# A change to a kernel

A Trainium2 kernel in raw Bass. Each change is traced through the code before it is run; then its result is given, and at the end why.

## The inputs

From the reference program:

~~~python
D_MODEL = 1024
BATCH = 1
SEQ = 256
DEPTH = 2
DN_ALPHA = (2.0 * DEPTH) ** 0.25
DN_BETA = (8.0 * DEPTH) ** -0.25
LN_EPS = 1e-5
RWKV_WIDTH = D_MODEL // 2
RWKV_HEAD = 64
RWKV_HEADS = RWKV_WIDTH // RWKV_HEAD
RWKV_W_RANK = 64
RWKV_A_RANK = 64
RWKV_G_RANK = 128
RWKV_GN_EPS = 1e-5 * RWKV_HEAD
RWKV_COLS = 3 * RWKV_WIDTH + RWKV_W_RANK + RWKV_A_RANK + RWKV_G_RANK
MLSTM_WIDTH = D_MODEL // 2
MLSTM_HEAD = 128
MLSTM_HEADS = MLSTM_WIDTH // MLSTM_HEAD
MLSTM_CONV = 4
MLSTM_CHUNK = 64
MLSTM_COLS = 4 * MLSTM_WIDTH + 2 * MLSTM_HEADS
FOX_HEAD = 64
FOX_HEADS = D_MODEL // FOX_HEAD
FOX_WIDTH = FOX_HEADS * FOX_HEAD
FOX_QBLOCK = 128
FOX_COLS = 4 * FOX_WIDTH + FOX_HEADS
PEER_HEADS = 8
PEER_NKEYS = 128
PEER_EXPERTS = PEER_NKEYS * PEER_NKEYS
PEER_TOPK = 16
PEER_DKEY = 256
PEER_DHALF = PEER_DKEY // 2
PEER_TOKBLOCK = 128
kernel_name = 'hybrid_rwkv7_mlstm_fox_peer'
~~~

The reference program's inputs, by name, type and shape:

~~~text
x: float32 [1, 256, 1024]
l0_w_in: float32 [1024, 3848]
l0_rwkv_mu: float32 [1792]
l0_rwkv_w0: float32 [512]
l0_rwkv_w_up: float32 [64, 512]
l0_rwkv_a0: float32 [512]
l0_rwkv_a_up: float32 [64, 512]
l0_rwkv_g_up: float32 [128, 512]
l0_rwkv_k_k: float32 [512]
l0_rwkv_k_a: float32 [512]
l0_rwkv_r_k: float32 [8, 64]
l0_rwkv_ln_g: float32 [8, 64]
l0_rwkv_ln_b: float32 [8, 64]
l0_mlstm_conv_w: float32 [4, 1024]
l0_mlstm_conv_b: float32 [1024]
l0_mlstm_ig_b: float32 [4]
l0_mlstm_fg_b: float32 [4]
l0_mlstm_hn_g: float32 [4, 128]
l0_mlstm_hn_b: float32 [4, 128]
l0_w_out: float32 [1024, 1024]
l0_ln1_g: float32 [1024]
l0_ln1_b: float32 [1024]
l0_peer_wq: float32 [1024, 2048]
l0_peer_k1: float32 [8, 128, 128]
l0_peer_k2: float32 [8, 128, 128]
l0_peer_u: float32 [16384, 1024]
l0_peer_v: float32 [16384, 1024]
l0_ln2_g: float32 [1024]
l0_ln2_b: float32 [1024]
l1_w_in: float32 [1024, 4112]
l1_fox_qn_g: float32 [16, 64]
l1_fox_kn_g: float32 [16, 64]
l1_fox_f_b: float32 [16]
l1_w_out: float32 [1024, 1024]
l1_ln1_g: float32 [1024]
l1_ln1_b: float32 [1024]
l1_peer_wq: float32 [1024, 2048]
l1_peer_k1: float32 [8, 128, 128]
l1_peer_k2: float32 [8, 128, 128]
l1_peer_u: float32 [16384, 1024]
l1_peer_v: float32 [16384, 1024]
l1_ln2_g: float32 [1024]
l1_ln2_b: float32 [1024]
~~~

## The kernel

This version passes the check below. Parts that the changes do not touch are left out, as marked.

~~~python
from contextlib import ExitStack
import concourse.bass as bass
from concourse import mybir
F32 = mybir.dt.float32
U32 = mybir.dt.uint32
ALU = mybir.AluOpType
ACT = mybir.ActivationFunctionType
AX_X = mybir.AxisListType.X
P = 128
D = 1024
SEQ = 256
NB = SEQ // P
# ... lines 13 to 15 left out
RW = 512
RH, RN = 8, 64
RT = RW // P
CH = 64
NCH = SEQ // CH
RWKV_COLS = 3 * RW + 64 + 64 + 128
MW = 512
MH, MN = 4, 128
# ... lines 24 to 33 left out
DVE_ROWS = SLOTS - PE_ROWS
STRIP = 256
WRING = 3
BIG = 3.0e38
# ... lines 38 to 41 left out
def parameter_rows():
    rows, at = {}, 0
# ... lines 44 to 46 left out
        rows[name] = (at, n)
        at += n
    return rows, at
def attention_plan(b):
    order = []
    for s in range(FH + 3):
        if s < FH:
            order.append(("att", FH * b + s))
        if 2 <= s < FH + 2:
            order.append(("att_turn", FH * b + s - 2))
        if s >= 3 and (s - 3) % 2:
            order.append(("att_out", (FH * b + s - 3) // 2))
    return order
# ... lines 60 to 74 stand in the diff
        if b == 0:
            plan.append(("key_turn", 4))
        plan += [("x_turn", 2), ("fox_qk", 4), ("fox_v", 2), ("fox_og", 2), ("fox_f", 1), ("fox_rms", 4)]
        plan += [(name, 1) for name, _ in attention_plan(b)]
# ... lines 79 to 81 left out
def build(nc, T, out):
    ROWS, NROWS = parameter_rows()
    ctx = ExitStack()
    with ctx:
# ... lines 86 to 88 left out
        def S(name):
            if name not in sems:
                sems[name] = ctx.enter_context(nc.semaphore(name))
            return sems[name]
# ... lines 93 to 103 left out
        def claim(pe, name, k):
            n = ticket[(name, k)]
            if n >= 8:
                before, i = order[n - 8]
                pe.wait_ge(S(before + "_taken"), i + 1)
            return bank(name, k)
        def await_filled(eng, name, k):
            eng.wait_ge(S("banks_filled"), fills[(name, k)])
        def full(eng, name, k):
            await_filled(eng, name, k)
            return bank(name, k)
        ident = sb("ident", [P, P])
        pair_ones = sb("pair_ones", [P, P])
        ones = sb("ones", [P, SEQ])
        score_mask = sb("score_mask", [P, 2, P])
# ... lines 119 to 126 left out
        small = sb("small", [P, 4])
        cexp = sb("cexp", [P, 6])
        def par(name, i=0):
            at, n = ROWS[name]
            return pars[:, at + i:at + i + 1]
# ... lines 132 to 139 left out
        A = sb("arena", [P, ARENA])
        def cut(at, n):
            assert at + n <= ARENA, (at, n)
            return A[:, at:at + n]
# ... lines 144 to 165 left out
        def next_strip(pe):
            n = strip_at[0]
            strip_at[0] += 1
            pe.wait_ge(S(f"strip_loaded{n % WRING}"), 16 * (n // WRING + 1))
            return wring[:, n % WRING]
        prows = cut(24064, P)
        R = cut(0, 14 * SEQ)
        r_all, k_all, v_all = cut(0, 1024), cut(1024, 1024), cut(2048, 1024)
        xwa, xg = cut(3072, SEQ), cut(3328, SEQ)
        waup, gup = cut(3584, RW), cut(4096, RW)
        mq_all, mk_all, mv_all, mo_all = (cut(4608 + 1024 * i, 1024) for i in range(4))
        AR = cut(8704, 2048).rearrange("p (t b two n) -> p t b two n", t=RT, b=NB, two=2)
        beta_all, kappa_all, g_all, bonus_all = (cut(10752 + 1024 * i, 1024) for i in range(4))
        v_tok = cut(14848, 1024).rearrange("p (b c) -> p b c", b=NB)
# ... lines 180 to 182 left out
        SC = cut(15872, 8192).rearrange("p (u f n) -> p u f n", u=16, f=4)
        a_all, logw, cumw, pinv, pprev, pfull, kk_all, tmp = (cut(24064 + 1024 * i, 1024) for i in range(8))
        Dm, DT, Tm, LM = (cut(24064 + 2048 * i, 2048).rearrange("p (u n) -> p u n", u=16) for i in range(4))
# ... lines 186 to 191 stand in the diff
        mr = sb("mrows", [P, 6, SEQ])
        pend = sb("pend", [P, RT, NCH])
        gcol = sb("gcol", [P, 4 * MH])
        stat = sb("stat", [P, 4, 16])
        dcol = sb("dcol", [P, 8])
# ... lines 197 to 231 left out
        RS = cut(30720, 2048).rearrange("p (t n) -> p t n", t=16)
# ... lines 233 to 239 left out
        class Steps:
            def __init__(self, eng, name):
                self.eng, self.sem, self.n = eng, S(name), 0
            def then(self, ins):
                ins.then_inc(self.sem, 1)
                self.n += 1
            def settle(self):
                self.eng.wait_ge(self.sem, self.n)
# ... lines 248 to 250 left out
        def _(sp):
# ... lines 252 to 264 left out
            for name, src in srcs:
                at, n = ROWS[name]
                sp.dma_start(prows[at:at + n, :], R2(src)).then_inc(S("params_loaded"), 16)
            for name, src in (("r_k", "l0_rwkv_r_k"), ("ln_g", "l0_rwkv_ln_g"), ("ln_b", "l0_rwkv_ln_b"),
                              ("qn_g", "l1_fox_qn_g"), ("kn_g", "l1_fox_kn_g")):
                at, n = ROWS[name]
                sp.dma_start(prows[at:at + n, :], T[src].rearrange("(t h) n -> t (h n)", h=2)).then_inc(S("params_loaded"), 16)
            at, n = ROWS["conv_w"]
            sp.dma_start(prows[at:at + n, :], T["l0_mlstm_conv_w"].rearrange("j (t c) -> (j t) c", c=P)).then_inc(S("params_loaded"), 16)
            at, n = ROWS["conv_b"]
            sp.dma_start(prows[at:at + n, :], R2(T["l0_mlstm_conv_b"])).then_inc(S("params_loaded"), 16)
            for name in ("hn_g", "hn_b"):
                at, n = ROWS[name]
                sp.dma_start(prows[at:at + n, :], T["l0_mlstm_" + name]).then_inc(S("params_loaded"), 16)
            sp.wait_ge(S("constants"), 1)
            for i, lo, name, n in ((0, 0, "l0_mlstm_ig_b", MH), (1, 0, "l0_mlstm_fg_b", MH), (2, 0, "l1_fox_f_b", FH),
                                   (2, 64, "l1_fox_f_b", FH)):
                sp.dma_start(small[lo:lo + n, i:i + 1], T[name].rearrange("(h o) -> h o", o=1)).then_inc(S("small_loaded"), 16)
# ... lines 283 to 309 left out
                sp.wait_ge(S("x_normed"), 7 + b)
                sp.dma_start(out[0, b * P:(b + 1) * P, :], xres[:, b, :]).then_inc(S("stored"), 16)
            sp.wait_ge(S("stored"), 16 * NB)
# ... lines 313 to 319 stand in the diff
            st.settle()
            for i, eps in enumerate((LN_EPS, 1e-5 * RN, FN * 1e-6)):
                st.then(pool.memset(cexp[:, 2 + i:3 + i], eps))
            st.then(pool.iota(iota16[:], pattern=[[1, TOPK]], base=0, channel_multiplier=0,
                              allow_small_or_imprecise_dtypes=True))
            st.settle()
# ... lines 326 to 332 stand in the diff
                keep(score_mask[:, i, :], [[1, P]], -1 if i % 2 == 0 else 0, -1)
            keep(causal_st[:, 0:P], [[1, P]], 0, -1)
            keep(causal_st[:, 2 * P:3 * P], [[1, P]], 0, -1)
            keep(causal_ts[:, SEQ:SEQ + P], [[-1, P]], 0, 1, ALU.is_ge, -1e30)
# ... lines 337 to 357 left out
            pool.sem_inc(S("constants"), 1)
# ... lines 359 to 365 left out
            def gathers(b, tab, ring, stage, row, first, turns, slot_free):
                base = staged[0]
                staged[0] += turns * (UNROLL // RING)
                def turn(i):
                    for k in range(UNROLL // RING):
# ... lines 371 to 376 left out
                        pool.wait_ge(S("indices_staged"), i * (UNROLL // RING) + (base + k + 1))
# ... lines 378 to 406 left out
        def _(pe):
            mm, tp = nc.tensor.matmul, nc.tensor.transpose
            filled, nth = [0], {}
            def done(ins, name):
                assert fills[(name, nth.get(name, 0))] == filled[0] + 1
                nth[name] = nth.get(name, 0) + 1
                filled[0] += 1
                ins.then_inc(S("banks_filled"), 1)
            def turn_x(first, b, i):
                for half in range(2):
                    ps = claim(pe, "x_turn", first + half).rearrange("p (k n) -> p k n", k=4)
                    for q in range(4):
                        c = (4 * half + q) * P
                        last = tp(ps[:, q, :], xres[:, b, c:c + P], ident[:])
                    done(last, "x_turn")
            def project(ps, w, c0, cols, tok=slice(0, SEQ)):
                for k in range(KT):
# ... lines 424 to 457 stand in the diff
                            t = 2 * half + q
# ... lines 459 to 469 stand in the diff
                        ps = claim(pe, "token_turn", NB * i + b).rearrange("p (t n) -> p t n", t=RT)
                        for t in range(RT):
                            last = tp(ps[:, t, :], src[:, t * SEQ + b * P:t * SEQ + (b + 1) * P], ident[:])
                        done(last, "token_turn")
# ... lines 474 to 481 left out
                for g in range(4):
                    ps = claim(pe, "ab", g).rearrange("p (u n) -> p u n", u=4)
                    for q in range(4):
                        u = 4 * g + q
                        b, h = UNITS[u]
                        t, lo = h // 2, 64 * (h % 2)
                        c = t * SEQ + b * P
# ... lines 489 to 494 stand in the diff
                    for g in range(4):
                        pe.wait_ge(S("merge_ready"), 4 * i + g + 1)
                        ps = claim(pe, "inv_t", nt).rearrange("p (u n) -> p u n", u=4)
# ... lines 498 to 514 left out
                pe.wait_ge(S("m_rows"), 1)
# ... lines 516 to 526 left out
                for i in range(2):
# ... lines 528 to 532 left out
                    done(last, "mx_row")
                for h in range(MH):
                    ps = claim(pe, "qk", h)
# ... lines 536 to 542 stand in the diff
                        for q in range(2):
                            h = 2 * i + q
# ... lines 545 to 550 left out
                for c in range(NCH):
                    b, lo = c // 2, CH * (c % 2)
                    rows = slice(lo, lo + CH)
# ... lines 554 to 557 left out
                    ps = claim(pe, "seq_u", c)
                    pe.wait_ge(S("seq_x_taken"), c + 1)
                    for h in range(RH):
# ... lines 561 to 569 stand in the diff
                            t, hp = h // 2, 64 * (h % 2)
                            cols = slice(h * RN, (h + 1) * RN)
# ... lines 572 to 577 stand in the diff
                        ps = claim(pe, "y_turn", NB * i + b).rearrange("p (t n) -> p t n", t=RT)
                        for t in range(RT):
                            last = tp(ps[:, t, :], src[:, b * 512 + t * P:b * 512 + (t + 1) * P], ident[:])
# ... lines 581 to 590 left out
            def chunk_rows(c, ps, which, products, name):
                b, lo = c // 2, CH * (c % 2)
                rows = slice(lo, lo + CH)
                def on_state(h, start, stop):
                    hp = 64 * (h % 2)
                    return mm(ps[rows, h * RN:(h + 1) * RN], AR[hp:hp + 64, h // 2, b, which, rows],
                              state[hp:hp + 64, h // 2, :], start=start, stop=stop, skip_group_check=True)
                last_far = max(h for h in range(RH) if 64 * (h % 2) != lo)
                opened = False
                for h in range(RH):
                    near = c > 0 and 64 * (h % 2) == lo
                    if near:
                        on_state(h, not opened, False)
                        opened = True
                    for i, (f, rhs) in enumerate(products):
                        last = mm(ps[rows, h * RN:(h + 1) * RN], SC[rows, UNIT[(b, h)], f, rows],
                                  rhs[rows, h * RN:(h + 1) * RN], start=not opened,
                                  stop=(c == 0 and h == RH - 1 and i == len(products) - 1), skip_group_check=True)
                        opened = True
                if c:
                    last.then_inc(S("row_tile_done"), 1)
                    far_waits[0] += 1
                    pe.wait_ge(S("row_tile_done"), far_waits[0])
                    for h in range(RH):
                        if 64 * (h % 2) != lo:
                            last = on_state(h, False, h == last_far)
                done(last, name)
# ... lines 618 to 671 left out
            def experts(l, b):
                n = 2 * l + b
                ps = [claim(pe, "experts", 2 * n + c) for c in range(2)]
                def rows(i):
                    for s in range(UNROLL):
                        j = s % RING
                        first = isinstance(i, int) and s == 0
                        pe.wait_ge(S("diags_made"), i * UNROLL + (PE_ROWS * n + s + 1))
                        pe.wait_ge(S(f"v_row{j}"), i * (16 * UNROLL // RING) + 16 * (SLOTS // RING * n + s // RING + 1))
                        mm(ps[0], diag[:, s % DIAGS, :], ring_v[:, j, 0:512], start=first, stop=True, skip_group_check=True)
                        mm(ps[1], diag[:, s % DIAGS, :], ring_v[:, j, 512:1024], start=first, stop=True, skip_group_check=True
                           ).then_inc(S("v_rows_done"), 1)
# ... lines 684 to 748 left out
        def _(act):
            st = Steps(act, "scalar_step")
            af = nc.scalar.activation
            def taken(ins, name):
                ins.then_inc(S(name + "_taken"), 1)
            def copy(out_, in_):
                return nc.scalar.copy(out_, in_)
            ZERO, ONE, EPS_LN, EPS_RWKV, EPS_FOX = (cexp[:, i:i + 1] for i in range(5))
            def root(ready, n, ap, bias, scale, sem):
                act.wait_ge(S(ready), n)
                af(ap, ap, ACT.Sqrt, bias=bias, scale=scale).then_inc(S(sem), 1)
            def ln_root(e):
                root("ln_var", e + 1, lnmv[:, NORMS[e][1], 1:2], EPS_LN, 1.0, "ln_std")
            def take_x(first, b):
                for half in range(2):
                    ps = full(act, "x_turn", first + half)
# ... lines 765 to 798 stand in the diff
                        for q in range(2):
                            t = 2 * half + q
                            last = af(dst[:, t * SEQ:(t + 1) * SEQ], ps[:, q * SEQ:(q + 1) * SEQ], ACT.Sigmoid,
                                      bias=par(bias, t), scale=1.0)
                        taken(last, name)
                for half in range(2):
# ... lines 805 to 835 stand in the diff
                root("head_var", 2, stat[:, 1, 0:NB * RH], EPS_RWKV, 1.0 / RN, "head_std")
                for i, (g, bb) in enumerate((("ln_g", "ln_b"), ("hn_g", "hn_b"))):
                    for b in range(NB):
                        ps = full(act, "y_turn", NB * i + b)
                        for t in range(RT):
                            last = af(yT[:, 4 * i + t, b * P:(b + 1) * P], ps[:, t * P:(t + 1) * P], ACT.Identity,
                                      bias=par(bb, t), scale=par(g, t))
# ... lines 843 to 850 stand in the diff
                          "key_turn")
            def peer_scores0():
# ... lines 853 to 869 left out
            def activate(l, b):
# ... lines 871 to 873 left out
                af(g, g, ACT.Exp).then_inc(S("gate_exp"), 1)
                act.wait_ge(S("hidden"), n + 1)
                af(ga[:, b, :], hid[:, b, :], ACT.Gelu).then_inc(S("gelued"), 1)
            def diags(l, b):
                n = 2 * l + b
                act.wait_ge(S("weights"), n + 1)
                with act.Fori(0, PE_ROWS // UNROLL) as i:
                    for k in range(UNROLL // RING):
                        act.wait_ge(S("v_rows_done"), i * UNROLL + (PE_ROWS * n + RING * k + 1))
                        copy(gstage[:, k, :], ga[:, b, bass.ds(i * UNROLL + RING * k, RING)]).then_inc(S("weights_staged"), 1)
# ... lines 884 to 889 left out
            def mixer1(b):
# ... lines 891 to 893 left out
                for i in range(4):
                    dst = qc[:, 4 * i:4 * i + 4, :] if i < 2 else kc[:, 4 * i - 8:4 * i - 4, tok]
# ... lines 896 to 904 left out
                copy(fw[:, :, 64:64 + FH], wring[:, n % WRING, :, 0:FH]).then_inc(S("f_weights"), 1)
# ... lines 906 to 909 left out
                af(fl, fl, ACT.Ln, bias=ONE).then_inc(S("f_log"), 1)
# ... lines 911 to 948 left out
        def _(dve):
            v = nc.vector
            st = Steps(dve, "vector_step")
            tt, ts, stt = v.tensor_tensor, v.tensor_scalar, v.scalar_tensor_tensor
            def go(ins):
                st.then(ins)
                st.settle()
            def taken(ins, name):
                ins.then_inc(S(name + "_taken"), 1)
            def layer_norm(e):
# ... lines 959 to 971 left out
                tt(xres[:, b, :], xres[:, b, :], ln_par[:, 1, :], ALU.add).then_inc(S("x_normed"), 1)
                dve.wait_ge(S("x_normed"), e + 1)
            def head_norm(x, scratch, groups, n, norms, sem):
                g = x.rearrange("p (g n) -> p g n", n=n)
                q = scratch.rearrange("p (g n) -> p g n", n=n)
                mean, ss = stat[:, 0, 0:groups], stat[:, 1, 0:groups]
                wide = lambda s: s.rearrange("p (g o) -> p g o", o=1).to_broadcast([P, groups, n])
                go(v.tensor_reduce(mean, g, AX_X, ALU.add))
                go(ts(mean, mean, 1.0 / n, None, ALU.mult))
                go(tt(g, g, wide(mean), ALU.subtract))
                go(tt(q, g, g, ALU.mult))
                v.tensor_reduce(ss, q, AX_X, ALU.add).then_inc(S("head_var"), 1)
                dve.wait_ge(S("head_std"), norms)
                go(v.reciprocal(ss, ss))
                tt(g, g, wide(ss), ALU.mult).then_inc(S(sem), 1)
            def log_sigmoid(z, t, o, ready, logged, n=1):
# ... lines 988 to 993 stand in the diff
                dve.wait_ge(S("params_taken"), 1)
                st.then(ts(kn8[:], pars[:, ROWS["kn_g"][0]:ROWS["kn_g"][0] + 8], float(FN) ** 0.5, None, ALU.mult))
                ts(one_mu[:], pars[:, 0:14], -1.0, 1.0, ALU.mult, ALU.add).then_inc(S("one_mu"), 1)
                for t in range(14):
                    dve.wait_ge(S("rwkv_scaled"), t + 1)
# ... lines 999 to 1033 stand in the diff
                    ins = v.tensor_tensor_scan(cumw[:, i * CH:(i + 1) * CH], ones[:, 0:CH], logw[:, i * CH:(i + 1) * CH], 0.0,
                                               ALU.mult, ALU.add)
                    if i < RT * NCH - 1:
                        st.then(ins)
                ins.then_inc(S("cum_ready"), 1)
                dve.wait_ge(S("cum_ready"), 1)
                tt(pprev, cumw, logw, ALU.subtract).then_inc(S("cum_ready"), 1)
# ... lines 1041 to 1050 left out
                for t in range(RT):
                    c = slice(t * SEQ, (t + 1) * SEQ)
                    ins = stt(tmp[:, c], r_all[:, c], par("r_k", t), k_all[:, c], ALU.mult, ALU.mult)
                ins.then_inc(S("head_products"), 1)
                dve.wait_ge(S("decays"), 1)
                view = lambda x: x.rearrange("p (t b n) -> p t b n", t=RT, b=NB)
                st.then(v.tensor_copy(pend[:], pfull.rearrange("p (t c n) -> p t c n", t=RT, c=NCH)[:, :, :, CH - 1]))
                st.then(tt(AR[:, :, :, 0, :], view(kk_all), view(pprev), ALU.mult))
                st.then(tt(AR[:, :, :, 1, :], view(r_all), view(pfull), ALU.mult))
# ... lines 1060 to 1065 stand in the diff
                for u in range(16):
                    ps = full(dve, "scores", u).rearrange("p (f n) -> p f n", f=2)
                    taken(tt(SC[:, u, :, :].rearrange("p (f g) n -> p f (g n)", f=2), ps,
# ... lines 1069 to 1084 left out
                for i, m in enumerate(LEVELS):
                    for g in range(4):
# ... lines 1087 to 1089 left out
                        tt(LM[:, us, :], SC[:, us, 0, :], wide(level_mask[:, i + 1, :]), ALU.mult).then_inc(S("merge_ready"), 1)
                    for g in range(4):
                        us = slice(4 * g, 4 * g + 4)
                        for which in ((DT,) if m == LEVELS[-1] else (Dm, DT)):
                            if which is Dm:
                                await_filled(dve, "inv_d", nd + 1)
                            ps = full(dve, "inv_d", nd).rearrange("p (u n) -> p u n", u=4)
                            if i == 0:
                                st.settle()
# ... lines 1099 to 1104 stand in the diff
                    ps = full(dve, "mx_row", i)
                    for q in range(2):
                        h = 2 * i + q
                        st.then(ts(scT[:, h, 0:SEQ], ps[:, q * SEQ:(q + 1) * SEQ], gcol[:, h:h + 1], 0.0, ALU.add, ALU.min))
                        ins = ts(scT[:, h, SEQ:SEQ + P], ps[:, q * SEQ + P:(q + 1) * SEQ], gcol[:, MH + h:MH + h + 1], 0.0,
# ... lines 1110 to 1113 left out
                    dve.wait_ge(S("mx_row_taken"), i + 1)
                    dve.sem_inc(S("mx_clamped"), 2)
                for h in range(MH):
# ... lines 1117 to 1138 stand in the diff
                        ps = full(dve, "seq_s", c).rearrange("p (t n) -> p t n", n=RN)
                        if c == 0:
                            taken(v.tensor_copy(state, ps[:, 0:RT, :]), "seq_s")
                        else:
                            taken(tt(state, state, ps[:, 0:RT, :], ALU.add), "seq_s")
                        dve.wait_ge(S("seq_s_taken"), c + 1)
# ... lines 1145 to 1150 stand in the diff
                dve.wait_ge(S("y_turn_taken"), 2)
                go(tt(yr, yr, bonus_all, ALU.add))
                go(tt(yr, yr, g_all, ALU.mult))
                dve.wait_ge(S("y_turn_taken"), 4)
                ym = cut(9728, 1024)
                tt(ym, ym, mo_all, ALU.mult).then_inc(S("mixed"), 1)
# ... lines 1157 to 1180 left out
            def route(l, b):
# ... lines 1182 to 1210 left out
                tt(g, csc, csc[:, :, 0:1].to_broadcast([P, EH, TOPK]), ALU.subtract).then_inc(S("gate_shifted"), 1)
            def weigh(l, b):
# ... lines 1213 to 1218 left out
                tt(ga[:, b, :], ga[:, b, :], gate[:, b, :], ALU.mult).then_inc(S("weights"), 1)
            def scale_x(l, b):
                for x in halves(b):
                    ts(x, x, ALPHA, None, ALU.mult).then_inc(S("sum_steps"), 1)
            def add_rows(l, b):
                n = 2 * l + b
                base = (2 + 2 * DVE_ROWS) * n
                with dve.Fori(0, DVE_ROWS // RING) as i:
                    for j in range(RING):
                        dve.wait_ge(S(f"v_row{j}"), i * 16 + 16 * (SLOTS // RING * n + PE_ROWS // RING + 1))
                        for c, x in enumerate(halves(b)):
                            dve.wait_ge(S("sum_steps"), i * (2 * RING) + (base + 2 * j + c + 1))
                            stt(x, ring_v[:, j, c * 512:(c + 1) * 512], ga[:, b, bass.ds(i * RING + (PE_ROWS + j), 1)], x,
                                ALU.mult, ALU.add).then_inc(S("sum_steps"), 1)
                dve.wait_ge(S("v_rows_done"), PE_ROWS * (n + 1) + RING)
                dve.wait_ge(S("sum_steps"), base + 2 + 2 * DVE_ROWS)
# ... lines 1235 to 1254 left out
            class Dots:
                def __init__(self, l, b):
                    self.n, self.b, self.s = 2 * l + b, b, 0
                def rows(self, count):
                    for s in range(self.s, min(self.s + count, SLOTS)):
                        j = s % RING
                        dve.wait_ge(S(f"u_row{j}"), 16 * (SLOTS // RING * self.n + s // RING + 1))
                        v.tensor_tensor_reduce(out=ring_u[:, j, :], in0=ring_u[:, j, :], in1=xres[:, self.b, :], scale=1.0,
                                               scalar=0.0, op0=ALU.mult, op1=ALU.add, accum_out=hid[:, self.b, s:s + 1]
                                               ).then_inc(S("u_rows_done"), 1)
                    self.s = min(self.s + count, SLOTS)
                def finish(self):
                    self.rows(SLOTS)
                    dve.wait_ge(S("u_rows_done"), SLOTS * (self.n + 1) + RING)
# ... lines 1269 to 1275 stand in the diff
                    tt(SQ[:, 4 * i:4 * i + 4, :], src, src, ALU.mult).then_inc(S("squares"), 1)
                dot.rows(20)
                dve.wait_ge(S("fox_f_taken"), b + 1)
# ... lines 1279 to 1281 left out
                ts(fneg[:, b * P:(b + 1) * P], c, -1.0, None, ALU.mult).then_inc(S("decay_rows"), 1)
# ... lines 1283 to 1286 left out
                for t in range(16):
                    gain = par("qn_g", t) if t < 8 else kn8[:, t - 8:t - 7]
                    x = qc[:, t, :] if t < 8 else kc[:, t - 8, b * P:(b + 1) * P]
                    ins = stt(x, x, gain, RS[:, t, :], ALU.mult, ALU.mult)
                    if t < 15:
                        st.then(ins)
                ins.then_inc(S("qk_normed"), 1)
                dot.rows(4)
                w = P * (b + 1)
                for s in range(FH + 4):
                    if s < FH:
# ... lines 1298 to 1301 left out
                        taken(v.tensor_tensor_reduce(out=lg[:, u % 4, 0:w], in0=ps, in1=causal_ts[:, SEQ + P - w:SEQ + P],
                                                     scale=1.0, scalar=-BIG, op0=ALU.add, op1=ALU.max,
                                                     accum_out=arec[:, u:u + 1]), "att")
                        dve.wait_ge(S("att_taken"), u + 1)
                        ts(amax[:, u:u + 1], arec[:, u:u + 1], -1.0, None, ALU.mult).then_inc(S("logits_max"), 1)
                    if 1 <= s < FH + 1:
# ... lines 1308 to 1311 left out
                        ts(prob[:, u % 4, 0:w], prob[:, u % 4, 0:w], arec[:, u:u + 1], None, ALU.mult).then_inc(S("probs_ready"), 1)
# ... lines 1313 to 1367 left out
~~~

## The check

Each version is built for the chip and then run in the instruction-level simulator with its race detector on. The run must end, and the outputs must be finite and agree with the reference within bounds. A version can fail by a data race, a semaphore race, a deadlock, NaN or inf, wrong values, a read of memory that it has not written, or a refusal by the build. The simulator fills memory that was never written with NaN and refuses most reads of bytes that still belong to an earlier tile. The race detector takes semaphore waits and drains, with what follows from them, as order. Queue order serves between TensorE's matmuls and transposes, except in the row-tile case below; on another engine it does not order a compute instruction's write after an earlier compute instruction's read, whatever the distance. It also counts as data races, when nothing orders them, two engines on one PSUM bank and 32-partition quadrant, reads included; two matmuls from different row tiles of one tiling mode into one bank and quadrant; and two Pool instructions in which different Q7 cores both read or both write the same 16 partitions, the cores being counted from each operand's start partition. A wait on an engine's compute instruction covers its earlier compute instructions. Most reads of SBUF or PSUM bytes last written under another tensor's name are refused, padding included.

## Change 1, to the kernel above

~~~diff
--- before.py
+++ after.py
@@ -60,15 +60,16 @@
 NORMS = [(0, 0), (0, 1), (1, 0), (2, 0), (1, 1), (2, 1), (3, 0), (3, 1)]
 NORM_LOADS = [sum(NORMS[i][0] != NORMS[i - 1][0] for i in range(1, e + 1)) + 1 for e in range(len(NORMS))]
 def bank_plan():
-    plan = [("params", 1), ("x_turn", 4), ("rwkv_in", 14), ("conv_in", 8), ("vo_in", 4), ("gates_in", 1),
-            ("lora_w", 2), ("lora_a", 2), ("lora_g", 2), ("kk_norm", 2), ("bonus", 2), ("token_turn", 6),
-            ("scores", 16), ("ab", 4)]
+    plan = [("x_turn", 4), ("params", 1), ("rwkv_in", 14), ("lora_w", 2), ("lora_a", 2), ("lora_g", 2), ("kk_norm", 2),
+            ("conv_in", 8), ("bonus", 2), ("token_turn", 6), ("scores", 16), ("ab", 4), ("vo_in", 4), ("gates_in", 1)]
     for m in LEVELS:
         plan.append(("inv_t", 4))
         plan.append(("inv_d", 4 if m == LEVELS[-1] else 8))
-    plan += [("mrow_turn", 1), ("mv_turn", 2), ("mx_row", 2), ("qk", 4), ("hnum", 4)]
+    plan += [("mrow_turn", 1), ("mv_turn", 2), ("mx_row", 2), ("qk", 4)]
     for c in range(NCH):
-        plan += [("seq_x", 1), ("seq_u", 1), ("seq_y", 1)] + ([("seq_s", 1)] if c < NCH - 1 else [])
+        plan += [("seq_x", 1), ("seq_u", 1)] + ([("seq_s", 1)] if c < NCH - 1 else []) + [("seq_y", 1)]
+        if c < NB:
+            plan.append(("hnum", 2))
     plan += [("y_turn", 4), ("mix_out", 4)]
     plan += [("x_turn", 4), ("key_turn", 4), ("peer_q", 8), ("peer_s", 8), ("experts", 2)]
     for b in range(NB):
@@ -186,6 +187,7 @@
         vaug = cut(32256, NB * MH * 132).rearrange("p (b h n) -> p b h n", b=NB, h=MH)
         scT = cut(33312, MH * 384).rearrange("p (h n) -> p h n", h=MH)
         seq_x, seq_u = cut(34848, RW), cut(35360, RW)
+        conv_sig = lambda t: cut(33312 + 1024 * t, 1024)
         state = cut(35872, RT * RN).rearrange("p (t n) -> p t n", t=RT)
         h_tok = mq_all
         yT = cut(8704, 2048).rearrange("p (k n) -> p k n", k=KT)
@@ -313,7 +315,11 @@
         @block.gpsimd
         def _(pool):
             st = Steps(pool, "pool_step")
-            for t, v in ((ident, 1.0), (pair_ones, 1.0), (ones, 1.0), (score_mask, 1.0),
+            st.then(pool.memset(ident[:], 1.0))
+            st.settle()
+            pool.affine_select(out=ident[:], in_=ident[:], compare_op=ALU.is_equal, fill=0.0, base=0, pattern=[[1, P]],
+                               channel_multiplier=-1).then_inc(S("ident_ready"), 1)
+            for t, v in ((pair_ones, 1.0), (ones, 1.0), (score_mask, 1.0),
                          (level_mask, 1.0), (level_one, 1.0), (small, 0.0), (causal_st, 1.0), (causal_ts, 0.0), (cexp, 1.0)):
                 st.then(pool.memset(t[:], v))
             st.then(pool.memset(vaug, 1.0))
@@ -326,7 +332,6 @@
             def keep(ap, pattern, base, mult, op=ALU.is_ge, fill=0.0):
                 st.then(pool.affine_select(out=ap, in_=ap, compare_op=op, fill=fill, base=base, pattern=pattern,
                                            channel_multiplier=mult))
-            keep(ident[:], [[1, P]], 0, -1, ALU.is_equal)
             keep(pair_ones[:, 0:64], [[0, 64]], 63, -1)
             keep(pair_ones[:, 64:128], [[0, 64]], -64, 1)
             for i in range(2):
@@ -424,34 +429,24 @@
                     last = mm(ps, w[:, k, c0:c0 + cols], xT[:, k, tok], start=(k == 0), stop=(k == KT - 1))
                 return last
             def mixer0():
-                pe.wait_ge(S("constants"), 1)
-                pe.wait_ge(S("params_loaded"), 16 * 14)
-                done(tp(claim(pe, "params", 0)[:, 0:NROWS], prows[0:NROWS, :], ident[0:NROWS, 0:NROWS]), "params")
+                pe.wait_ge(S("ident_ready"), 1)
                 pe.wait_ge(S("x_loaded"), 16)
                 for b in range(NB):
                     turn_x(2 * b, b, 0)
+                pe.wait_ge(S("params_loaded"), 16 * 14)
+                done(tp(claim(pe, "params", 0)[:, 0:NROWS], prows[0:NROWS, :], ident[0:NROWS, 0:NROWS]), "params")
                 pe.wait_ge(S("x_turn_taken"), 4)
-                for name, n in (("rwkv_in", 14), ("conv_in", 8)):
+                def two_tiles_a_strip(name, n):
                     for t in range(n):
                         if t % 2 == 0:
                             w = next_strip(pe)
                         done(project(claim(pe, name, t)[:, 0:SEQ], w, P * (t % 2), P), name)
-                for t in range(4):
-                    w = next_strip(pe)
-                    ps = claim(pe, "vo_in", t)
-                    for q in range(2):
-                        last = project(ps[:, q * SEQ:(q + 1) * SEQ], w, P * q, P)
-                    done(last, "vo_in")
-                w = next_strip(pe)
-                ps = claim(pe, "gates_in", 0)
-                project(ps[0:MH, 0:SEQ], w, 0, MH)
-                done(project(ps[0:MH, SEQ:2 * SEQ], w, MH, MH), "gates_in")
+                two_tiles_a_strip("rwkv_in", 14)
+                pe.wait_ge(S("constants"), 1)
                 pe.wait_ge(S("ups_loaded"), 48)
                 pe.wait_ge(S("lora_squashed"), 1)
                 for name, lo, hi, up, low in (("lora_w", 0, 64, waup, xwa), ("lora_a", 64, 128, waup, xwa),
                                               ("lora_g", 0, 128, gup, xg)):
-                    if name == "lora_g":
-                        pe.wait_ge(S("lora_squashed"), 2)
                     for half in range(2):
                         ps = claim(pe, name, half)
                         for q in range(2):
@@ -459,11 +454,14 @@
                             last = mm(ps[:, q * SEQ:(q + 1) * SEQ], up[lo:hi, t * P:(t + 1) * P], low[lo:hi, :],
                                       start=True, stop=True)
                         done(last, name)
-                for name, ready in (("kk_norm", 1), ("bonus", 2)):
+                def head_sums(name, ready):
                     pe.wait_ge(S("head_products"), ready)
                     for half in range(2):
                         done(mm(claim(pe, name, half), pair_ones[:], tmp[:, half * 512:(half + 1) * 512],
                                 start=True, stop=True), name)
+                head_sums("kk_norm", 1)
+                two_tiles_a_strip("conv_in", 8)
+                head_sums("bonus", 2)
                 pe.wait_ge(S("scan_operands"), 1)
                 for i, src in enumerate((v_all, beta_all, kappa_all)):
                     for b in range(NB):
@@ -489,6 +487,16 @@
                         last = mm(ps[:, q, :], AR[lo:lo + 64, t, b, 0, :], beta_all[lo:lo + 64, c:c + P],
                                   start=True, stop=True)
                     done(last, "ab")
+                for t in range(4):
+                    w = next_strip(pe)
+                    ps = claim(pe, "vo_in", t)
+                    for q in range(2):
+                        last = project(ps[:, q * SEQ:(q + 1) * SEQ], w, P * q, P)
+                    done(last, "vo_in")
+                w = next_strip(pe)
+                ps = claim(pe, "gates_in", 0)
+                project(ps[0:MH, 0:SEQ], w, 0, MH)
+                done(project(ps[0:MH, SEQ:2 * SEQ], w, MH, MH), "gates_in")
                 nt = nd = 0
                 for i, m in enumerate(LEVELS):
                     last_level = m == LEVELS[-1]
@@ -536,7 +544,7 @@
                     q, k = mq_all[:, h * SEQ:(h + 1) * SEQ], mk_all[:, h * SEQ:(h + 1) * SEQ]
                     mm(ps[:, 0:SEQ], k[:, 0:P], q, start=True, stop=True)
                     done(mm(ps[:, SEQ:SEQ + P], k[:, P:SEQ], q[:, P:SEQ], start=True, stop=True), "qk")
-                for b in range(NB):
+                def values(b):
                     for i in range(2):
                         pe.wait_ge(S("qk_taken"), 2 * i + 2)
                         ps = claim(pe, "hnum", 2 * b + i).rearrange("p (q n) -> p q n", q=2)
@@ -561,9 +569,7 @@
                         last = mm(ps[rows, h * RN:(h + 1) * RN], DT[rows, UNIT[(b, h)], rows],
                                   seq_x[rows, h * RN:(h + 1) * RN], start=True, stop=True)
                     done(last, "seq_u")
-                    ps = claim(pe, "seq_y", c)
                     pe.wait_ge(S("seq_u_taken"), c + 1)
-                    chunk_rows(c, ps, 1, [(3, v_tok[:, b, :]), (1, seq_u)], "seq_y")
                     if c < NCH - 1:
                         ps = claim(pe, "seq_s", c).rearrange("p (t n) -> p t n", n=RN)
                         for h in range(RH):
@@ -572,6 +578,10 @@
                             mm(ps[hp:hp + 64, t, :], kappa_tok[rows, b, cols], v_tok[rows, b, cols], start=True, stop=False)
                             last = mm(ps[hp:hp + 64, t, :], beta_tok[rows, b, cols], seq_u[rows, cols], start=False, stop=True)
                         done(last, "seq_s")
+                    ps = claim(pe, "seq_y", c)
+                    chunk_rows(c, ps, 1, [(3, v_tok[:, b, :]), (1, seq_u)], "seq_y")
+                    if c < NB:
+                        values(c)
                 for i, (src, sem) in enumerate(((y_tok, "y_normed"), (h_tok, "h_normed"))):
                     pe.wait_ge(S(sem), 1)
                     for b in range(NB):
@@ -765,34 +775,18 @@
                     taken(copy(xT[:, 4 * half:4 * half + 4, b * P:(b + 1) * P], ps.rearrange("p (k n) -> p k n", k=4)),
                           "x_turn")
             def mixer0():
-                act.wait_ge(S("constants"), 1)
                 for b in range(NB):
                     take_x(2 * b, b)
+                act.wait_ge(S("constants"), 1)
                 act.wait_ge(S("params_taken"), 1)
                 act.wait_ge(S("one_mu"), 1)
                 for t in range(14):
                     ps = full(act, "rwkv_in", t)[:, 0:SEQ]
                     af(R[:, t * SEQ:(t + 1) * SEQ], ps, ACT.Identity, bias=ZERO, scale=one_mu[:, t:t + 1]
                        ).then_inc(S("rwkv_scaled"), 1)
-                for t in range(8):
-                    ps = full(act, "conv_in", t)[:, 0:SEQ]
-                    dst = cut(4608 + t * SEQ, SEQ)
-                    af(dst, ps, ACT.Identity, bias=par("conv_b", t), scale=par("conv_w", 24 + t)).then_inc(S("conv_scaled"), 1)
-                for t in range(2):
-                    taken(copy(mv_all[:, t * 512:(t + 1) * 512], full(act, "vo_in", t)), "vo_in")
-                for t in range(2):
-                    taken(af(mo_all[:, t * 512:(t + 1) * 512], full(act, "vo_in", 2 + t), ACT.Sigmoid), "vo_in")
-                act.wait_ge(S("conv_in_taken"), 8)
-                for t in range(2):
-                    c = cut(4608 + t * 1024, 1024)
-                    af(SC_flat(t), c, ACT.Sigmoid).then_inc(S("conv_sigmoid"), 1)
-                act.wait_ge(S("small_loaded"), 64)
-                ps = full(act, "gates_in", 0)
-                af(mr[0:MH, 0, :], ps[0:MH, 0:SEQ], ACT.Identity, bias=small[0:MH, 0:1], scale=1.0)
-                taken(af(mr[0:MH, 1, :], ps[0:MH, SEQ:2 * SEQ], ACT.Identity, bias=small[0:MH, 1:2], scale=1.0), "gates_in")
                 act.wait_ge(S("rwkv_in_taken"), 14)
                 af(xg, xg, ACT.Sigmoid)
-                af(xwa[0:64, :], xwa[0:64, :], ACT.Tanh).then_inc(S("lora_squashed"), 2)
+                af(xwa[0:64, :], xwa[0:64, :], ACT.Tanh).then_inc(S("lora_squashed"), 1)
                 for name, dst, bias in (("lora_w", logw, "w0"), ("lora_a", a_all, "a0")):
                     for half in range(2):
                         ps = full(act, name, half)
@@ -805,31 +799,48 @@
                     taken(copy(g_all[:, half * 512:(half + 1) * 512], full(act, "lora_g", half)), "lora_g")
                 for half in range(2):
                     taken(af(tmp[:, half * 512:(half + 1) * 512], full(act, "kk_norm", half), ACT.Sqrt, bias=ZERO), "kk_norm")
-                act.wait_ge(S("m_abs"), 1)
-                st.then(af(mr[0:MH, 3, :], mr[0:MH, 3, :], ACT.Exp, scale=-1.0))
-                st.settle()
-                af(mr[0:MH, 3, :], mr[0:MH, 3, :], ACT.Ln, bias=ONE[0:MH]).then_inc(S("m_log"), 1)
                 act.wait_ge(S("cum_ready"), 1)
                 af(pfull, cumw, ACT.Exp)
                 af(pinv, cumw, ACT.Exp, scale=-1.0)
                 act.wait_ge(S("cum_ready"), 2)
                 af(pprev, pprev, ACT.Exp).then_inc(S("decays"), 1)
+                for t in range(8):
+                    ps = full(act, "conv_in", t)[:, 0:SEQ]
+                    dst = cut(4608 + t * SEQ, SEQ)
+                    af(dst, ps, ACT.Identity, bias=par("conv_b", t), scale=par("conv_w", 24 + t)).then_inc(S("conv_scaled"), 1)
                 for i, dst in enumerate((v_tok, beta_tok, kappa_tok)):
                     for b in range(NB):
                         taken(copy(dst[:, b, :], full(act, "token_turn", NB * i + b)), "token_turn")
-                act.wait_ge(S("m_neg"), 1)
-                af(mr[0:MH, 5, :], mr[0:MH, 5, :], ACT.Exp).then_inc(S("m_rows"), 1)
+                act.wait_ge(S("conv_in_taken"), 8)
+                for t in range(2):
+                    af(conv_sig(t), cut(4608 + t * 1024, 1024), ACT.Sigmoid).then_inc(S("conv_sigmoid"), 1)
+                for t in range(2):
+                    taken(copy(mv_all[:, t * 512:(t + 1) * 512], full(act, "vo_in", t)), "vo_in")
+                for t in range(2):
+                    taken(af(mo_all[:, t * 512:(t + 1) * 512], full(act, "vo_in", 2 + t), ACT.Sigmoid), "vo_in")
+                act.wait_ge(S("small_loaded"), 64)
+                ps = full(act, "gates_in", 0)
+                af(mr[0:MH, 0, :], ps[0:MH, 0:SEQ], ACT.Identity, bias=small[0:MH, 0:1], scale=1.0)
+                taken(af(mr[0:MH, 1, :], ps[0:MH, SEQ:2 * SEQ], ACT.Identity, bias=small[0:MH, 1:2], scale=1.0), "gates_in")
                 for i in range(len(LEVELS)):
                     for g in range(4):
                         taken(copy(Tm[:, 4 * g:4 * g + 4, :], full(act, "inv_t", 4 * i + g).rearrange("p (u n) -> p u n", u=4)),
                               "inv_t")
+                    if i == 1:
+                        act.wait_ge(S("m_abs"), 1)
+                        st.then(af(mr[0:MH, 3, :], mr[0:MH, 3, :], ACT.Exp, scale=-1.0))
+                        st.settle()
+                        af(mr[0:MH, 3, :], mr[0:MH, 3, :], ACT.Ln, bias=ONE[0:MH]).then_inc(S("m_log"), 1)
+                        act.wait_ge(S("m_neg"), 1)
+                        af(mr[0:MH, 5, :], mr[0:MH, 5, :], ACT.Exp).then_inc(S("m_rows"), 1)
                 for b in range(NB):
                     taken(copy(vaug[:, b, :, 0:MN], full(act, "mv_turn", b).rearrange("p (h n) -> p h n", h=MH)), "mv_turn")
                 for h in range(MH):
                     act.wait_ge(S("mx_clamped"), h + 1)
                     af(scT[:, h, :], scT[:, h, :], ACT.Exp).then_inc(S("m_weights"), 1)
-                root("head_var", 1, stat[:, 1, 0:NB * MH], EPS_LN, 1.0 / MN, "head_std")
                 for c in range(NCH):
+                    if c == NB:
+                        root("head_var", 1, stat[:, 1, 0:NB * MH], EPS_LN, 1.0 / MN, "head_std")
                     rows = slice(CH * (c % 2), CH * (c % 2) + CH)
                     taken(copy(seq_x[rows, :], full(act, "seq_x", c)[rows, :]), "seq_x")
                     taken(af(seq_u[rows, :], full(act, "seq_u", c)[rows, :], ACT.Copy, scale=-1.0), "seq_u")
@@ -843,8 +854,6 @@
                         taken(last, "y_turn")
                 ln_root(0)
                 ln_root(1)
-            def SC_flat(t):
-                return cut(24064 + 4096 + 1024 * t, 1024)
             def take_keys(l):
                 for i in range(4):
                     taken(copy(keyT[:, 4 * i:4 * i + 4, :], full(act, "key_turn", 4 * l + i).rearrange("p (q n) -> p q n", q=4)),
@@ -988,6 +997,36 @@
                 stt(t, z, -1.0, z, ALU.mult, ALU.max).then_inc(S(ready), 1)
                 dve.wait_ge(S(logged), n)
                 go(stt(o, z, 0.0, t, ALU.min, ALU.subtract))
+            def mlstm_values(b):
+                for i in range(2):
+                    n = 2 * b + i
+                    ps = full(dve, "hnum", n).rearrange("p (q n) -> p q n", q=2)
+                    d = dcol[:, 2 * n:2 * n + 2]
+                    go(v.tensor_copy(d, ps[:, :, MN]))
+                    go(stt(d, d, -1.0, d, ALU.mult, ALU.max))
+                    go(tt(d, d, gcol[:, 2 * MH + MH * b + 2 * i:2 * MH + MH * b + 2 * i + 2], ALU.max))
+                    go(v.reciprocal(d, d))
+                    for q in range(2):
+                        c = b * 512 + (2 * i + q) * MN
+                        ins = ts(h_tok[:, c:c + MN], ps[:, q, 0:MN], d[:, q:q + 1], None, ALU.mult)
+                        if q == 0:
+                            st.then(ins)
+                    taken(ins, "hnum")
+            def mlstm_rows():
+                dve.wait_ge(S("gates_in_taken"), 1)
+                rows = [mr[0:MH, i, :] for i in range(6)]
+                log_sigmoid(rows[1], rows[3], rows[1], "m_abs", "m_log")
+                go(v.tensor_tensor_scan(rows[3], ones[0:MH, :], rows[1], 0.0, ALU.mult, ALU.add))
+                go(tt(rows[2], rows[0], rows[3], ALU.subtract))
+                go(v.tensor_tensor_scan(rows[4], rows[2], rows[2], 0.0, ALU.max, ALU.max))
+                go(tt(rows[5], rows[3], rows[4], ALU.add))
+                go(ts(rows[5], rows[5], -1.0, None, ALU.mult))
+                ts(rows[4], rows[4], -1.0, None, ALU.mult).then_inc(S("m_neg"), 1)
+                dve.wait_ge(S("conv_sigmoid"), 1)
+                stt(mq_all, mq_all, float(MN) ** -0.5, conv_sig(0), ALU.mult, ALU.mult).then_inc(S("silu"), 1)
+                dve.wait_ge(S("conv_sigmoid"), 2)
+                tt(mk_all, mk_all, conv_sig(1), ALU.mult).then_inc(S("silu"), 1)
+                dve.wait_ge(S("silu"), 2)
             def mixer0():
                 dve.wait_ge(S("constants"), 1)
                 taken(v.tensor_copy(pars[:, 0:NROWS], full(dve, "params", 0)[:, 0:NROWS]), "params")
@@ -999,35 +1038,11 @@
                     ps = full(dve, "rwkv_in", t)
                     dst = R[:, t * SEQ + 1:(t + 1) * SEQ]
                     taken(stt(dst, ps[:, 0:SEQ - 1], par("mu", t), dst, ALU.mult, ALU.add), "rwkv_in")
-                for t in range(8):
-                    dve.wait_ge(S("conv_scaled"), t + 1)
-                    ps = full(dve, "conv_in", t)
-                    for back in (1, 2, 3):
-                        dst = cut(4608 + t * SEQ, SEQ)[:, back:SEQ]
-                        ins = stt(dst, ps[:, 0:SEQ - back], par("conv_w", 8 * (3 - back) + t), dst, ALU.mult, ALU.add)
-                        if back < 3:
-                            go(ins)
-                        else:
-                            taken(ins, "conv_in")
                 dve.wait_ge(S("rwkv_in_taken"), 14)
                 for t in range(RT):
                     st.then(ts(kk_all[:, t * SEQ:(t + 1) * SEQ], k_all[:, t * SEQ:(t + 1) * SEQ], par("k_k", t), None, ALU.mult))
                 st.settle()
                 tt(tmp, kk_all, kk_all, ALU.mult).then_inc(S("head_products"), 1)
-                dve.wait_ge(S("conv_sigmoid"), 1)
-                stt(mq_all, mq_all, float(MN) ** -0.5, cut(28160, 1024), ALU.mult, ALU.mult).then_inc(S("silu"), 1)
-                dve.wait_ge(S("conv_sigmoid"), 2)
-                tt(mk_all, mk_all, cut(29184, 1024), ALU.mult).then_inc(S("silu"), 1)
-                dve.wait_ge(S("silu"), 2)
-                dve.wait_ge(S("gates_in_taken"), 1)
-                rows = [mr[0:MH, i, :] for i in range(6)]
-                log_sigmoid(rows[1], rows[3], rows[1], "m_abs", "m_log")
-                go(v.tensor_tensor_scan(rows[3], ones[0:MH, :], rows[1], 0.0, ALU.mult, ALU.add))
-                go(tt(rows[2], rows[0], rows[3], ALU.subtract))
-                go(v.tensor_tensor_scan(rows[4], rows[2], rows[2], 0.0, ALU.max, ALU.max))
-                go(tt(rows[5], rows[3], rows[4], ALU.add))
-                go(ts(rows[5], rows[5], -1.0, None, ALU.mult))
-                ts(rows[4], rows[4], -1.0, None, ALU.mult).then_inc(S("m_neg"), 1)
                 dve.wait_ge(S("lora_w_taken"), 2)
                 go(ts(logw, logw, -float(2.718281828459045 ** -0.5), None, ALU.mult))
                 for i in range(RT * NCH):
@@ -1060,6 +1075,16 @@
                 go(tt(beta_all, kk_all, a_all, ALU.mult))
                 st.then(tt(beta_all, beta_all, pinv, ALU.mult))
                 tt(kappa_all, k_all, pinv, ALU.mult).then_inc(S("scan_operands"), 1)
+                for t in range(8):
+                    dve.wait_ge(S("conv_scaled"), t + 1)
+                    ps = full(dve, "conv_in", t)
+                    for back in (1, 2, 3):
+                        dst = cut(4608 + t * SEQ, SEQ)[:, back:SEQ]
+                        ins = stt(dst, ps[:, 0:SEQ - back], par("conv_w", 8 * (3 - back) + t), dst, ALU.mult, ALU.add)
+                        if back < 3:
+                            go(ins)
+                        else:
+                            taken(ins, "conv_in")
                 for half in range(2):
                     c = slice(half * 512, (half + 1) * 512)
                     taken(tt(bonus_all[:, c], full(dve, "bonus", half), v_all[:, c], ALU.mult), "bonus")
@@ -1099,6 +1124,8 @@
                             taken(tt(which[:, us, :], which[:, us, :], ps, ALU.subtract), "inv_d")
                             nd += 1
                     dve.wait_ge(S("inv_d_taken"), nd)
+                    if i == 1:
+                        mlstm_rows()
                 taken(v.tensor_copy(gcol[:], full(dve, "mrow_turn", 0)[:, 0:16]), "mrow_turn")
                 dve.wait_ge(S("mrow_turn_taken"), 1)
                 for i in range(2):
@@ -1117,22 +1144,6 @@
                     dve.wait_ge(S("m_weights"), h + 1)
                     go(tt(scT[:, h, :], scT[:, h, :], causal_st[:], ALU.mult))
                     taken(tt(scT[:, h, :], full(dve, "qk", h)[:, 0:384], scT[:, h, :], ALU.mult), "qk")
-                for n in range(4):
-                    b, i = n // 2, n % 2
-                    ps = full(dve, "hnum", n).rearrange("p (q n) -> p q n", q=2)
-                    d = dcol[:, 2 * n:2 * n + 2]
-                    go(v.tensor_copy(d, ps[:, :, MN]))
-                    go(stt(d, d, -1.0, d, ALU.mult, ALU.max))
-                    go(tt(d, d, gcol[:, 2 * MH + MH * b + 2 * i:2 * MH + MH * b + 2 * i + 2], ALU.max))
-                    go(v.reciprocal(d, d))
-                    for q in range(2):
-                        c = b * 512 + (2 * i + q) * MN
-                        ins = ts(h_tok[:, c:c + MN], ps[:, q, 0:MN], d[:, q:q + 1], None, ALU.mult)
-                        if q == 0:
-                            st.then(ins)
-                    taken(ins, "hnum")
-                dve.wait_ge(S("hnum_taken"), 4)
-                head_norm(h_tok, mk_all, NB * MH, MN, 1, "h_normed")
                 for c in range(NCH):
                     b, rows = c // 2, slice(CH * (c % 2), CH * (c % 2) + CH)
                     if c < NCH - 1:
@@ -1145,6 +1156,11 @@
                         tt(state, state, pend[:, :, c:c + 1].to_broadcast([P, RT, RN]), ALU.mult).then_inc(S("state_ready"), 1)
                         dve.wait_ge(S("state_ready"), c + 1)
                     taken(v.tensor_copy(y_tok[rows, b * 512:(b + 1) * 512], full(dve, "seq_y", c)[rows, :]), "seq_y")
+                    if c < NB:
+                        mlstm_values(c)
+                    if c == NB - 1:
+                        dve.wait_ge(S("hnum_taken"), 4)
+                        head_norm(h_tok, mk_all, NB * MH, MN, 1, "h_normed")
                 dve.wait_ge(S("seq_y_taken"), NCH)
                 head_norm(y_tok, kk2, NB * RH, RN, 2, "y_normed")
                 yr = cut(8704, 1024)
@@ -1269,7 +1285,7 @@
                     dve.sem_inc(S("hidden"), 1)
             def mixer1(b, dot):
                 v.memset(fw, 0.0).then_inc(S("f_zeroed"), 1)
-                dot.rows(24)
+                dot.rows(40)
                 for i in range(4):
                     dve.wait_ge(S("fox_qk_taken"), 4 * b + i + 1)
                     src = qc[:, 4 * i:4 * i + 4, :] if i < 2 else kc[:, 4 * i - 8:4 * i - 4, b * P:(b + 1) * P]
~~~

### Trace

1. Hunks in order.
- `bank_plan`: reorders tickets. `x_turn` precedes `params`; `conv_in` follows `kk_norm`; `vo_in`/`gates_in` follow `ab`; per chunk `seq_s` precedes `seq_y`; `hnum` pairs are placed after `seq_y` for c = 0, 1.
- `conv_sig`: new arena view at 33312 + 1024t.
- Pool: `ident` is built first and signals `ident_ready`; the later `keep(ident...)` is removed.
- PE `mixer0`: starts on `ident_ready`, waits `constants` later, follows the new order, and drops the `lora_squashed` 2 wait.
- PE chunk loop: `seq_s` moved before `seq_y`, `values(c)` added.
- ACT `mixer0`: same reorder; `m_abs`/`m_log`/`m_rows` moved after level 1; `lora_squashed` increments by 1; the first `root` moved to c == NB; `SC_flat` removed.
- DVE: `mlstm_values` and `mlstm_rows` become helpers, `conv_in` follows `scan_operands`, `head_norm(h_tok)` goes into c = 1, `dot.rows(24)` becomes 40.

2. Does PE fill banks in plan order, as `assert fills[...] == filled[0] + 1` demands? By tickets: `x_turn` 0-3, `params` 4, `rwkv_in` 5-18, `lora_w` 19-20, `lora_a` 21-22, `lora_g` 23-24, `kk_norm` 25-26, `conv_in` 27-34, `bonus` 35-36, `token_turn` 37-42, `scores` 43-58, `ab` 59-62, `vo_in` 63-66, `gates_in` 67. PE code runs in the same sequence. In the chunk loop PE does `seq_x`, `seq_u`, `seq_s`, `seq_y`, then `values(c)` with `claim(pe, "hnum", 2 * b + i)`, which is the plan's order. The assert holds.

3. Does `ident` reach PE finished? `st.then(pool.memset(ident[:], 1.0))`, `st.settle()` with n = 1, then `affine_select(...).then_inc(S("ident_ready"), 1)`; PE opens with `pe.wait_ge(S("ident_ready"), 1)`. Nothing rewrites `ident`. Its `is_equal` with base 0, pattern [[1, P]], multiplier -1 is the old `keep`. ACT's `take_x` uses plain `copy`, with no `cexp`, so doing it before `constants` reads nothing unset. Settled.

4. Can the front half deadlock? `conv_in` 7 is ticket 34 and needs order[26], `kk_norm` 1, taken by ACT before its conv loop. `bonus` 0 (35) needs `conv_in` 0 taken; DVE reaches conv after `scan_operands`, which needs ACT's `decays`, and ACT issues `decays` before its conv loop. `head_products` 2 comes from DVE before the `decays` wait. `scores` 0 (43) needs `bonus` 0, taken by DVE right after conv. `vo_in` 0 (63) needs `scores` 12; `gates_in` (67) needs `ab` 0. Every taker precedes its dependant. The place where SP issues the `ups_loaded` transfers is left out; no fault can be read there.

5. Is `lora_squashed` of 1 enough for `xg`? ACT does `af(xg, ...)` and then the Tanh with the increment; a wait on the later instruction covers the earlier one under the stated check. `pe.wait_ge(S("lora_squashed"), 1)` therefore covers both.

6. Does `conv_sig` collide? Its halves are 33312-34336 and 34336-35360; `vaug` ends at 32256 + 1056 = 33312, and `LM` ends at 32256. In `mixer0` the overlap is with `scT` (33312-34848) and `seq_x` (34848-35360). DVE writes `scT` only after `mlstm_rows` ends in `dve.wait_ge(S("silu"), 2)`, and ACT writes `seq_x` only after its `mx_clamped` waits, which DVE signals later still. The lifetimes do not meet.

7. Does the level-1 exchange close? ACT takes `inv_t` of level 1, then waits `m_abs`. DVE takes that level's `inv_d`, then `mlstm_rows` waits `gates_in_taken` (already given), raises `m_abs`, waits `m_log`, and raises `m_neg`. ACT answers `m_log` and then `m_rows`. PE at level 2 merely waits on `merge_ready`. It terminates.

8. Now the swap of `seq_s` and `seq_y`. Who reads `state` and who writes it? `chunk_rows(c, ps, 1, ..., "seq_y")` calls `on_state` for c > 0, whose moving operand is `state[hp:hp + 64, h // 2, :]`. DVE, in chunk c < NCH - 1 with NCH = 4, does `ps = full(dve, "seq_s", c)`, then for c > 0 `taken(tt(state, state, ps[:, 0:RT, :], ALU.add), "seq_s")`, then the multiply by `pend` with `state_ready`. The only wait before that write is `await_filled`, that is `banks_filled` at the ticket of `seq_s` c.

Before the change, `seq_y` c was filled earlier than `seq_s` c, so the count reaching `seq_s` implied that the state reads of `seq_y` were complete. Now `fills[("seq_s", c)]` comes first and covers only `seq_x`, `seq_u` and `seq_s`.

Chunk c = 0: `near` is false and `if c:` is skipped, so `seq_y` 0 does not touch `state`; DVE's `tensor_copy` into it is harmless.

Chunk c = 1: lo = 64, so the near heads are the odd ones, hp = 64. PE does `done(last, "seq_s")`, claims `seq_y` 1, then issues `on_state` for heads 1, 3, 5, 7, and, after `row_tile_done`, for heads 0, 2, 4, 6. Meanwhile DVE, released by `seq_s` 1, rewrites all of `state`.

Chunk c = 2 repeats it with lo = 0. Chunk c = 3 has no update.

9. Could some other wait order them? Between `seq_s` and `seq_y` PE waits only inside `claim` (the `_taken` of eight tickets back) and on its own `row_tile_done`; neither holds DVE. On DVE, nothing stands between `if c < NCH - 1:` and the `full`; `full(dve, "seq_y", c)` comes after both state writes. The `state_ready` count orders a DVE write before later PE reads, not after these. The Trainium skill's architecture overview says engines run in parallel and synchronise only through semaphores, and that unsynced access to the same memory is a real hazard. PE read and DVE write of the same SBUF bytes are unordered.

Values would also suffer: `seq_y` needs the state at the chunk's start, and DVE may already have advanced it. The detector meets the unordered pair first.

10. Remaining places. `head_norm(h_tok, ...)` at c = 1 waits `head_std` 1; ACT's `root` at c == 2 comes before `seq_x` 2 and after its c = 1 copies, so it does not lock. `values(b)` waits `qk_taken` 2i + 2, given before the chunk loop on DVE. `dot.rows(40)` is capped by `min(..., SLOTS)` and keeps the per-row waits.

11. Weighing: plan order, `ident`, `conv_sig` and the exchange between ACT and DVE hold. The finding is step 8: at c = 1 the update of `state` on DVE has no order against the `on_state` reads of `seq_y` on PE. It holds on every schedule, since no semaphore links them; wrong values rank behind it. The forecast is a data race on `state`.

Verdict before the run: it fails with a data race (chance of passing: 4 in 100).

### Result

The version failed with a data race.

~~~text
RaceCondition: Single-core race (core 0)
WRITE(arena) without proper synchronization with prior op READ(arena) which is PE instruction #704, but this WRITE is only synchronized with PE instructions through #701.
Prior Instruction I-3686 :  PE Matmult out=[dt.float32@psum_set+265280:[[4096, 64], [1, 64]]] in=[dt.float32@arena_set+2362400:[[36352, 64], [1, 64]], dt.float32@arena_set+2335424:[[36352, 64], [1, 64]]] start_tensor_calc=False stop_tensor_calc=False tile_size=(64, 64) tile_position=(64, 64) 
Current Instruction I-7640 : DVE TensorTensor wait:S[banks_filled]>=142 out=[dt.float32@arena_set+35872:[[36352, 128], [1, 256]]] in=[dt.float32@arena_set+35872:[[36352, 128], [1, 256]], dt.float32@psum_set+2560:[[4096, 128], [1, 256]]] op=AluOpType.add  update:S[seq_s_taken]++1
  F
~~~

## Trying a fix

Step 8 found it. The DVE TensorTensor on `arena` at 35872 is the c = 1 add into `state`, released by `banks_filled` >= 142, the fill of `seq_s` 1. PE #704 is an `on_state` read of `seq_y` 1, while that wait reaches only #701. The update needs the fill of `seq_y` c as well.

~~~diff
--- before.py
+++ after.py
@@ -1152,4 +1152,5 @@
                             taken(v.tensor_copy(state, ps[:, 0:RT, :]), "seq_s")
                         else:
+                            await_filled(dve, "seq_y", c)
                             taken(tt(state, state, ps[:, 0:RT, :], ALU.add), "seq_s")
                         dve.wait_ge(S("seq_s_taken"), c + 1)
~~~

The new wait covers all near and far `on_state` reads of `seq_y` 1 and 2 before the add and the `pend` multiply. Chunk 0 reads no state and needs none. PE can reach `seq_y` c without this update: its claims need `seq_u` 0 and `seq_u` 1 taken, by ACT. So no deadlock appears. The new PE order stays. The risk is a later fault in parts not yet reached, such as `head_norm` or `dot.rows(40)`. Chance of passing: 85 in 100.

The patched version passed the check.

The pass confirms that the wait for the fill of `seq_y` c closes the race and that no later fault shows; the patched version was not run on a chip. The patch cures the fault. In place, the add has to follow those reads. The new PE order stays, but at c = 1 and 2 the update no longer overlaps `seq_y`; only chunk 0 keeps that overlap. No other place needs mending.

## Why change 1 failed

Of PE's own work, a wait on a fill protects only what PE issued up to that fill. In the original order `seq_y` was filled before `seq_s`, so DVE's wait for the fill of `seq_s` also kept the in-place update of `state` behind the reads of `seq_y`. A chip would be exposed too (not run): the Trainium skill's architecture overview calls unsynced concurrent access a real hazard, and `seq_y` could read an advanced state.

The trace in hindsight. The forecast was right. Step 8 decided it: it compared the fill that DVE waits for with the place of the `state` reads, and found c = 1 as the first chunk at risk. Step 9 rightly found no other semaphore between the two; its remark on `state_ready` rests on a PE wait that is not printed. The ticket recount of steps 2 and 4 holds: `vo_in` 0 at 63 needs ticket 55, `scores` 12. Step 4 noted that the `ups_loaded` transfers are left out. Step 7 says that PE at level 2 "merely" waits on `merge_ready`, which is too strong: `claim(pe, "inv_t", nt)` also waits for the bank filled eight tickets earlier, and part of the PE code of a level is left out. The patched version ran to the end, so no deadlock hid behind the race, in the places of steps 4, 7 and 10 either.

To carry over. When a producer block is moved ahead of another on one engine, check whether a consumer's wait on the moved block's count was also protecting buffers that the overtaken block still reads or writes, here `state` read by `seq_y`.
